# A change to a kernel

A Trainium2 kernel in raw Bass. Each change is traced through the code before it is run; then its result is given, and at the end why.

## The inputs

From the reference program:

~~~python
D_MODEL = 1024
BATCH = 1
SEQ = 1024
DEPTH = 1
MIX_WIDTH = D_MODEL
SB_HEADS = 8
SB_HEAD_DIM = 64
SB_WIDTH = SB_HEADS * SB_HEAD_DIM
SB_SCALE = SB_HEAD_DIM ** -0.5
MLA_HEADS = 4
QK_NOPE = 128
QK_ROPE = 64
V_DIM = 128
Q_LORA = 256
KV_LORA = 128
MLA_WIDTH = MLA_HEADS * V_DIM
MLA_SCALE = (QK_NOPE + QK_ROPE) ** -0.5
ROPE_BASE = 10000.0
IN_COLS = 3 * SB_WIDTH + Q_LORA + KV_LORA + QK_ROPE
D_FF = 4 * D_MODEL
BLOCK_Q = 128
NORM_EPS = 1e-6
_first_inputs = first_inputs
_narrow_inputs = first_inputs
MEM_LEN = 256
BRANCH_WIDTH = 512
N_BRANCHES = 5
GDN_HEADS = 4
GDN_HEAD_DIM = 128
GDN_CONV = 4
GDN_CHUNK = 64
CONF_WIDTH = 31
SWA_Q_HEADS = 8
SWA_KV_HEADS = 2
SWA_HEAD_DIM = 64
WINDOW = 128
REL_BUCKETS = 32
REL_MAX_DIST = 128
LRU_BLOCKS = 8
LRU_BLOCK_W = BRANCH_WIDTH // LRU_BLOCKS
LRU_CONV = 4
LRU_C = 8.0
XATTN_HEADS = 4
XATTN_HEAD_DIM = BRANCH_WIDTH // XATTN_HEADS
IN_COLS_2 = sum(SPLIT_SIZES)
_first_inputs_2 = second_inputs
def setup_inputs(seed=0):
    out = dict(first_inputs(seed))
    for name, value in second_inputs(seed + 1).items():
        if name != "x":
            out[name + "_2"] = value
    return out
def setup_inputs(seed=0):
    import zlib
    import numpy as np
    out = dict(_drawn_inputs(seed))
    spreads = {}
    factors = {'g_pre_2': 3.256,
     'g_post_2': 6.338,
     'b_in_2': 7.649,
     'a_log_2': 3.627,
     'a_dt_bias_2': 2.75,
     'a_norm_g_2': 26.596,
     'b_dw_b_2': 2.77,
     'b_ln_g_2': 29.917,
     'b_ln_b_2': 32.864,
     'c_sinks_2': 200.0,
     'rel_bias_2': 200.0,
     'd_conv_b_2': 62.376,
     'd_w_a_2': 64.0,
     'd_b_a_2': 64.0,
     'd_w_x_2': 64.0,
     'd_b_x_2': 42.896,
     'd_lambda_2': 56.408,
     'g_mem_2': 4.809,
     'd_conv_w_2': 8.0}
    for name, (base, spread) in spreads.items():
        noise = np.random.default_rng([zlib.crc32(name.encode()), seed]).standard_normal(out[name].shape)
        drawn = base * np.exp(spread * noise) if base else spread * noise
        out[name] = __import__('jax').numpy.asarray(drawn.astype(out[name].dtype))
    for name, factor in factors.items():
        out[name] = (out[name] * factor).astype(out[name].dtype)
    return out
~~~

## The kernel

This version passes the check below. Parts that the changes do not touch are left out, as marked.

~~~python
from collections import namedtuple
from contextlib import ExitStack, contextmanager
from math import pi
import numpy as np
import concourse.bass as bass
from concourse import mybir
F32 = mybir.dt.float32
I32 = mybir.dt.int32
F32R = mybir.dt.float32r
ALU = mybir.AluOpType
ACT = mybir.ActivationFunctionType
AX = mybir.AxisListType
P = 128
S = 1024
NB = S // P
D = 1024
DC = D // P
# ... lines 18 to 93 left out
class Mem:
    def __init__(self, nc):
# ... lines 96 to 100 left out
        self.res = self.at("res", A_RES, F32, DC, S)
# ... lines 102 to 125 left out
    def take_split(self, name, *shape):
        n = int(np.prod(shape))
        self.top += -self.top % 8
        parts = [self.at(f"{name}_{part}", self.top + j * n, F32R, *shape) for j, part in enumerate(("hi", "lo"))]
# ... lines 130 to 157 left out
def load_phase(nc, m, d):
# ... lines 159 to 164 left out
    with phase(nc, "params_in", "x_in", "pos_in", "reduced", "sines", "signed", "tables_out") as (
            block, params_in, x_in, pos_in, reduced, sines, signed, tables_out):
        @block.sync
        def _(sp):
# ... lines 169 to 171 left out
            sp.dma_start(m.res, d["x"].rearrange("(k p) t -> p k t", p=P)).then_inc(x_in, 16)
# ... lines 173 to 175 left out
            sp.wait_ge(x_in, 16)
# ... lines 177 to 301 left out
def gemm_phase(nc, m, w, src, kc, tiles, finish, bias=None, func=None, out=None, dst=None, tile0=0, reload=None):
# ... lines 303 to 308 left out
    with phase(nc, "weights_a", "weights_b", "w_hi", "w_lo", "product_done", "evacuated", "squared", "x_hi", "x_lo",
               "stored_a", "stored_b", "reloaded") as (
            block, weights_a, weights_b, w_hi, w_lo, product_done, evacuated, squared, x_hi, x_lo, stored_a, stored_b,
            reloaded):
        landed = (weights_a, weights_b)
# ... lines 314 to 326 left out
        def _(sp):
            def load(i, s):
                if not start(i):
                    sp.wait_ge(w_lo, 2 * i + s - 1)
                sp.dma_start(raw[:, s].rearrange("p k f -> p (k f)"), w[2 * i + s]).then_inc(landed[s], 16)
# ... lines 332 to 358 left out
        def _(act):
            def high(i, s):
                act.wait_ge(landed[s], 16 * i + 16)
# ... lines 362 to 396 left out
def rows_phase(nc, m, src, kc, w, width, tiles, out=None, dst=None):
# ... lines 398 to 400 left out
    res = dst if out is None else m.take(tiles, width)
    with phase(nc, "weights_in", "w_hi", "w_lo", "rows_done", "rows_kept", "rows_out") as (
            block, weights_in, w_hi, w_lo, rows_done, rows_kept, rows_out):
        @block.sync
        def _(sp):
            sp.dma_start(wt, w).then_inc(weights_in, 16)
            if out is not None:
                sp.wait_ge(rows_kept, tiles)
                sp.dma_start(out.rearrange("i p f -> p i f"), res).then_inc(rows_out, 16)
# ... lines 410 to 434 left out
        def _(act):
# ... lines 436 to 439 left out
            for i in range(tiles):
                act.wait_ge(rows_done, i + 1)
                act.activation(res[:, i], m.ps[:, i % 4, 0:width], ACT.Copy).then_inc(rows_kept, 1)
SB_LIM = 30.0
def woven(*lanes):
    due = [[next(lane), n, lane] for n, lane in enumerate(lanes)]
    while due:
        turn = min(due, key=lambda entry: (entry[0], entry[1]))
        at = next(turn[2], None)
        if at is None:
            due.remove(turn)
        else:
            turn[0] = at
# ... lines 453 to 475 left out
def attention_phase(nc, m, d):
# ... lines 477 to 502 left out
    N = 32
# ... lines 504 to 509 left out
    with phase(nc, "staged_a", "staged_b", "q_scaled", "z_done", "low_done", "exp_done", "ln_done", "sp_ready",
# ... lines 511 to 522 left out
        def _(sp):
# ... lines 524 to 544 left out
            woven(stick(), latent())
        @block.tensor
        def _(pe):
# ... lines 548 to 673 left out
            woven(stick(), latent())
        @block.scalar
        def _(act):
# ... lines 677 to 755 left out
            woven(stick(), latent())
# ... lines 757 to 775 left out
        def _(dve):
            def stick():
                for u in range(U + 2):
# ... lines 779 to 787 left out
                    if u >= 2 and plan.ends(u - 2):
# ... lines 789 to 791 left out
                        dve.tensor_copy(m.res[:, i, g * HALF:(g + 1) * HALF], o_ps).then_inc(o_kept, 1)
# ... lines 793 to 799 left out
            def latent():
# ... lines 801 to 837 left out
                for t in range(T + 1):
# ... lines 839 to 845 left out
                    if t >= 1:
# ... lines 847 to 849 left out
                        dve.tensor_copy(m.res[:, 4 + w // NB, w % NB * P:(w % NB + 1) * P], l_ps[:, 0:P]).then_inc(l_kept, 1)
# ... lines 851 to 857 left out
            woven(stick(), latent())
# ... lines 859 to 927 left out
    def index(self, kind, tile, half=1):
# ... lines 929 to 952 left out
def mixer_phase(nc, m, d):
# ... lines 954 to 968 left out
    res, ga, gb, acc, u = m.take(3, S), m.take(S), m.take(S), m.take(S), m.take(S + wide_pad)
    ab, ab_raw, ab_w = m.take(NB, 8), m.take(DC, 8), m.take_split("ab", DC, 8)
    sx, se, sw, sw2, sacc, sea = (m.take(NB * 4 + 4) for _ in range(6))
    merged = m.res
# ... lines 973 to 1023 left out
    with phase(nc, "weights_a", "weights_b", "w_hi", "w_lo", "unit_done", "kept_act", "kept_dve", "zeroed", "short_chain",
# ... lines 1025 to 1042 left out
            block, weights_a, weights_b, w_hi, w_lo, unit_done, kept_act, kept_dve, zeroed, short_chain,
# ... lines 1044 to 1061 left out
        landed, stored = (weights_a, weights_b), (stored_a, stored_b, stored_c)
# ... lines 1063 to 1070 left out
        def _(sp):
            def weights():
                for n, (kind, j) in enumerate(st.slots):
                    yield pace(max(st.done_at[n - 2], 0)) if n >= 2 else -10.0 + n
                    if n >= 2:
                        sp.wait_ge(w_lo, n - 1)
                    to = raw[:, n % 2]
                    if kind == "in2":
                        sp.dma_start(to, d["w_in2"][j]).then_inc(landed[n % 2], 16)
                    elif kind == "gate":
                        sp.dma_start(to, d["w_gate"][j]).then_inc(landed[n % 2], 16)
                    elif kind == "br":
                        sp.dma_start(to, d["w_br"][j // DC, j % DC // 2]).then_inc(landed[n % 2], 16)
                    else:
                        sp.dma_start(to, d["w_out"][j]).then_inc(landed[n % 2], 16)
# ... lines 1086 to 1135 left out
            def windows():
                for w in range(U):
# ... lines 1138 to 1159 left out
                    cut = slice(n * P, (n + 1) * P) if n == 0 else slice((n - 1) * P, (n + 1) * P)
                    for half in range(2):
                        sp.dma_start(wk[64 * half:64 * half + 64, n % 2, :, 0:width],
                                     d["in2"][T_CK].rearrange("(a p) t -> p a t", a=2)[:, :, cut]).then_inc(wk_in[n % 2], 16)
                    sp.dma_start(wv[:, n % 2, 0:width], d["in2"][T_CV, :, cut]).then_inc(wk_in[n % 2], 16)
# ... lines 1165 to 1212 left out
            def residual():
                yield pace(st.n_merge + 4)
                sp.wait_ge(merged_lo, DC)
                sp.dma_start(m.res, d["res"].rearrange("k p t -> p k t")).then_inc(reloaded, 16)
                sp.wait_ge(reloaded, 16)
            woven(residual(), weights(), long_stores(), memory(), delta_in(), delta_out(), band(), windows(), windows_out(), lru(),
                  conformer(), branches())
        @block.tensor
        def _(pe):
            def gemm():
                for n, unit in enumerate(st.units):
                    s = None if unit.slot is None else unit.slot % 2
                    out = gp[st.bank(n)] if unit.kind != "ab" else gp[st.bank(n)][0:8]
                    for k in range(unit.kc):
# ... lines 1227 to 1244 left out
                        else:
                            cut = slice((unit.at + k) * P, (unit.at + k + 1) * P)
                            hi, lo = ws.hi[:, s, cut], ws.lo[:, s, cut]
# ... lines 1248 to 1406 left out
            def windows():
                for w in range(U + 1):
# ... lines 1409 to 1423 left out
                    if w < U:
# ... lines 1425 to 1437 left out
                        else:
                            pe.wait_ge(wq_in, 16 * (n + 1))
                            pe.wait_ge(wk_in[n % 2], 48 * (n // 2 + 1))
                            for t in range(2):
                                for half in range(2):
                                    part = slice(64 * half, 64 * half + 64)
                                    mm = pe.matmul(pb[half][:, t * MEM:t * MEM + width], wq[part, 0, 2 * g + t],
                                                   wk[part, n % 2, g, 0:width], start=True, stop=True)
# ... lines 1446 to 1496 left out
            woven(prepare(), inverse(), scan(), windows(), lru(), memory(), decay_rates(), conformer(), gemm())
        @block.scalar
        def _(act):
            run = Tables(act)
            def gemm():
                def high(n):
                    act.wait_ge(landed[n % 2], 16 * (n // 2) + 16)
# ... lines 1504 to 1512 left out
                for n, unit in enumerate(st.units):
# ... lines 1514 to 1520 left out
                    elif unit.kind == "in2":
# ... lines 1522 to 1536 left out
                        else:
# ... lines 1538 to 1540 left out
                            run(halves(res[:, q % 3])[h], ps, ACT.Identity, bias=shift).then_inc(kept_act, 1)
                            if h == 1:
                                act.wait_ge(kept_act, st.kept_by_act(n + 1))
                                act.dma_start(d["in2"][j], res[:, q % 3]).then_inc(stored[q % 3], 16)
# ... lines 1545 to 1562 left out
            def convolved():
                for q in range(N_CONV):
# ... lines 1565 to 1567 left out
                    if j < T_DX:
                        run(res[:, q % 3], res[:, q % 3], ACT.Silu).then_inc(silu_done, 1)
                        act.wait_ge(silu_done, j + 1)
                    act.dma_start(d["in2"][j], res[:, q % 3]).then_inc(stored[q % 3], 16)
# ... lines 1572 to 1759 left out
            woven(prepare(), inverse(), scan(), windows(), lru(), memory(), decay_rates(), rates(), conformer(), convolved(),
# ... lines 1761 to 1769 left out
        def _(dve):
            def short_convs():
# ... lines 1772 to 1775 left out
                for q in range(N_CONV):
# ... lines 1777 to 1781 left out
                    for k in range(CONVK):
                        yield pace(st.index("in2", j) + 1) + 1.0 + 1.8 * k
                        xs, to = x[:, q % 2], res[:, q % 3]
# ... lines 1785 to 1985 left out
            def windows():
                for w in range(U + 2):
# ... lines 1988 to 1998 left out
                    if 1 <= w <= U:
# ... lines 2000 to 2012 left out
                        part = sc[:, r, :, 0:width]
                        dve.tensor_tensor(part, part, ri[:, r].unsqueeze(2).to_broadcast([P, 4, width]), ALU.mult).then_inc(p_scaled, 1)
# ... lines 2015 to 2063 left out
                        dve.wait_ge(y_hi, q + 1)
                        dve.tensor_tensor(y.lo[:, k], raw_y[:, q % 4], y.hi[:, k].bitcast(F32), ALU.subtract).then_inc(y_lo, 1)
            def products():
                for n, unit in enumerate(st.units):
                    if unit.kind != "br":
                        continue
                    yield pace(n + 1) + 0.2
                    b, t, h = unit.tile // DC, unit.tile % DC, unit.half
                    gate, to = halves(sg[:, t % 2])[h], halves(merged[:, t])[h]
                    gated = st.index("gate", unit.tile, h)
                    if n == st.n_in2 + 4:
                        for r in range(3):
                            dve.wait_ge(stored[r], 16 * ((len(held) + 2 - r) // 3))
                    dve.wait_ge(*kept(gated))
                    dve.wait_ge(unit_done, n + 1)
                    if b == BRANCHES[0]:
                        dve.tensor_tensor(to, gate, gp[st.bank(n)], ALU.mult).then_inc(kept_dve, 1)
                    else:
                        dve.tensor_tensor(gate, gate, gp[st.bank(n)], ALU.mult).then_inc(kept_dve, 1)
                        dve.wait_ge(*kept(n))
                        dve.tensor_tensor(to, to, gate, ALU.add).then_inc(added, 1)
            def merged_split():
                for k in range(DC):
                    yield merged_due(k) + 1.2
                    dve.wait_ge(merged_hi, k + 1)
                    dve.tensor_tensor(m.split.lo[:, k], merged[:, k], m.split.hi[:, k].bitcast(F32), ALU.subtract).then_inc(merged_lo, 1)
            woven(prepare(), inverse(), scan(), windows(), band(), lru(), memory(), decay_rates(), conformer(), short_convs(),
                  branches(), products(), merged_split(), long_convs())
A_Y = A_WORK + 6 * S
A_T = A_Y + 2 * DC * S
FeedUnit = namedtuple("FeedUnit", "kind tile half slot")
class Feed:
    def __init__(self):
        self.slots, self.units = [], []
        self.passes("o", 0)
        for part in range(FF_PARTS):
            base = part * DC
            if part == 0:
                self.slots += [("up", 0), ("up", 1)]
                s = len(self.slots) - 2
                self.units += [FeedUnit("up", t, h, s + t) for h in range(2) for t in range(2)]
            for j in range(2 if part == 0 else 0, DC):
                self.both("up", base + j)
            if part < FF_PARTS - 1:
                for j in range(DC):
                    self.both("down", base + j)
            else:
                self.passes("down", base)
        self.done_at = {u.slot: n + 1 for n, u in enumerate(self.units)}
    def passes(self, kind, base):
        for h in range(2):
            for j in range(DC):
                self.slots.append((kind, base + j))
                self.units.append(FeedUnit(kind, base + j, h, len(self.slots) - 1))
    def both(self, kind, tile):
        self.slots.append((kind, tile))
        self.units += [FeedUnit(kind, tile, h, len(self.slots) - 1) for h in range(2)]
    def index(self, kind, tile, half):
        return next(n for n, u in enumerate(self.units) if (u.kind, u.tile, u.half) == (kind, tile, half))
    def ups(self, n):
        return sum(u.kind == "up" for u in self.units[:n])
    def adds(self, n):
        return n - self.ups(n)
def feed_phase(nc, m, d, ao):
    st = Feed()
    N, RING, TICK = len(st.units), 6, 5.5
    m.clear(top=A_WORK)
    raw, ws = m.take(2, S), m.take_split("w", 2, S)
    hidden = Split(m.at("hidden_hi", A_Y, F32R, DC, S), m.at("hidden_lo", A_Y + DC * S, F32R, DC, S))
    square = m.at("hidden_plain", A_Y + DC * S, F32, DC, S)
    xn = m.split
    plain = m.at("normed_plain", A_SPLIT + DC * S, F32, DC, S)
    m.clear(top=A_T)
    tmp, sq, total = m.take(2, HALF), m.take(2, HALF), m.take(2, HALF)
    gains = m.take(DC)
    res = m.res
    free = m.at("free", A_SPLIT, F32, DC, S)
    sum_a = [total[:, 0], halves(free[:, 6])[1]]
    sum_b = [total[:, 1], halves(free[:, 7])[1]]
    root, both_roots = total[:, 0], total[:, 1]
# ... lines 2144 to 2149 stand in the diff
        return st.adds(st.index(kind, tile, half) + 1)
    def hidden_by(tile, half):
        return st.ups(st.index("up", tile, half) + 1)
    def sum_of(n):
# ... lines 2154 to 2169 stand in the diff
        def _(sp):
            def weights():
                for n, (kind, j) in enumerate(st.slots):
                    yield slot_due(n) - 6.0
                    if n >= 2:
                        sp.wait_ge(w_lo, n - 1)
                    if kind == "o":
                        source = d["w_o"][j]
                    elif kind == "up":
                        source = d["w_mlp"][j // DC * 2 * DC + j % DC]
                    else:
                        source = d["w_mlp"][j // DC * 2 * DC + DC + j % DC]
# ... lines 2182 to 2197 stand in the diff
                sp.wait_ge(spilled, 128)
            woven(weights(), residual(), spill())
        @block.tensor
        def _(pe):
            def units():
                for n, (kind, j, h, slot) in enumerate(st.units):
                    source = {"o": ao, "up": xn, "down": hidden}[kind]
                    bank = m.ps[:, n % RING]
                    for kk in range(DC):
                        yield TICK * (n + kk / DC)
                        if kk == 0:
                            pe.wait_ge(w_lo, slot + 1)
                            if n >= RING:
                                if st.units[n - RING].kind == "up":
                                    pe.wait_ge(relu_done, st.ups(n - RING + 1))
                                else:
                                    pe.wait_ge(added, st.adds(n - RING + 1))
                        if kind == "up" and j == 0:
                            if kk % 2:
                                pe.wait_ge(lo_odd, 4 * h + kk // 2 + 1)
                            else:
                                pe.wait_ge(lo_even, 4 * h + kk // 2 + 1)
                        if kind == "down" and j % DC == 0:
                            pe.wait_ge(h_lo, hidden_by(j + kk, h))
                        cut = slice(kk * P, (kk + 1) * P)
                        hi, lo = ws.hi[:, slot % 2, cut], ws.lo[:, slot % 2, cut]
                        xh, xl = halves(source.hi[:, kk])[h], halves(source.lo[:, kk])[h]
                        pe.matmul(bank, hi, xh, start=kk == 0, stop=False)
                        pe.matmul(bank, hi, xl, start=False, stop=False)
                        mm = pe.matmul(bank, lo, xh, start=False, stop=kk == DC - 1)
# ... lines 2228 to 2241 stand in the diff
                        pe.wait_ge(fin_logged, 1)
# ... lines 2243 to 2248 stand in the diff
        @block.scalar
        def _(act):
            act.preload_act_table_set(LN_EXP)
            def weights():
                for n in range(len(st.slots)):
                    yield slot_due(n) + 0.1
                    act.wait_ge(landed[n % 2], 16 * (n // 2) + 16)
                    if n >= 2:
                        act.wait_ge(unit_done, st.done_at[n - 2])
                    act.activation(ws.hi[:, n % 2], raw[:, n % 2], ACT.Copy).then_inc(w_hi, 1)
            def hidden_units():
                for n, (kind, j, h, _) in enumerate(st.units):
                    if kind != "up":
                        continue
                    u = st.ups(n)
                    yield TICK * (n + 1) + 0.0
                    act.wait_ge(unit_done, n + 1)
                    if u >= 2:
                        act.wait_ge(squared, u - 1)
                    act.activation(tmp[:, u % 2], m.ps[:, n % RING], ACT.Relu).then_inc(relu_done, 1)
# ... lines 2269 to 2275 stand in the diff
                        n = h * DC + j
                        act.wait_ge(added, added_by("o", j, h))
# ... lines 2278 to 2284 stand in the diff
                    act.activation(total[:, h], total[:, h], ACT.Exp, scale=-0.5).then_inc(mlp_rooted, 1)
                    for j in range(DC):
# ... lines 2287 to 2293 stand in the diff
                        n = h * DC + j
                        act.wait_ge(added, added_by("down", last_down + j, h))
                        if n >= 2:
                            act.wait_ge(fin_added, sum_of(n - 2))
                        act.activation(sq[:, j % 2], halves(res[:, j])[h], ACT.Square).then_inc(fin_squared, 1)
# ... lines 2299 to 2305 stand in the diff
                        act.wait_ge(u_scaled, DC)
                    act.activation(root, a_ps, ACT.Ln, bias=m.c(C_EPS, 1), scale=1.0 / D).then_inc(fin_logged, 1)
                    act.wait_ge(fin_logged, h + 1)
                    if h == 0:
                        act.wait_ge(sums_done, 2)
# ... lines 2311 to 2326 stand in the diff
                for n in range(len(st.slots)):
                    yield slot_due(n) + 1.3
                    pool.wait_ge(w_hi, n + 1)
                    pool.tensor_tensor(ws.lo[:, n % 2], raw[:, n % 2], ws.hi[:, n % 2].bitcast(F32), ALU.subtract).then_inc(w_lo, 1)
            def low():
                for h in range(2):
                    for j in range(1, DC, 2):
                        yield o_end[h] + 6.7 + 1.1 * j
                        pool.wait_ge(mlp_hi, h * DC + j + 1)
                        pool.tensor_tensor(halves(xn.lo[:, j])[h], halves(plain[:, j])[h], halves(xn.hi[:, j])[h].bitcast(F32),
# ... lines 2337 to 2343 stand in the diff
            woven(low(), weights())
        @block.vector
        def _(dve):
            dve.tensor_tensor(gains, m.p("final_g", 0, 8), m.p("pre_g", 0, 8), ALU.mult).then_inc(gains_ready, 1)
            def adds():
                for n, (kind, j, h, _) in enumerate(st.units):
                    if kind == "up":
# ... lines 2351 to 2358 stand in the diff
                for n, (kind, j, h, _) in enumerate(st.units):
                    if kind != "up":
                        continue
                    u = st.ups(n)
                    part = halves(square[:, j % DC])[h]
                    yield TICK * (n + 1) + 0.9
                    dve.wait_ge(relu_done, u + 1)
                    dve.tensor_tensor(part, tmp[:, u % 2], tmp[:, u % 2], ALU.mult).then_inc(squared, 1)
                    yield TICK * (n + 1) + 2.4
# ... lines 2368 to 2374 stand in the diff
                        dve.wait_ge(mlp_squared, h * DC + j + 1)
# ... lines 2376 to 2381 stand in the diff
                            dve.wait_ge(mlp_rooted, h + 1)
                        dve.scalar_tensor_tensor(halves(plain[:, j])[h], halves(res[:, j])[h], m.p("mlp_g", j), total[:, h],
                                                 ALU.mult, ALU.mult).then_inc(mlp_scaled, 1)
                        if j % 2:
# ... lines 2386 to 2392 stand in the diff
                        n = h * DC + j
                        if n == 1:
                            dve.wait_ge(mlp_scaled, 2 * DC)
                        dve.wait_ge(fin_squared, n + 1)
                        if j >= 2:
                            dve.wait_ge(fin_added, h * (DC - 1) + j - 1)
                        dve.tensor_tensor(sum_a[h], sq[:, 0] if j == 1 else sum_a[h], sq[:, j % 2], ALU.add).then_inc(fin_added, 1)
                        dve.wait_ge(pre_squared, n + 1)
# ... lines 2401 to 2419 stand in the diff
                            dve.wait_ge(u_hi, h * DC + j)
# ... lines 2421 to 2431 stand in the diff
    norm_phase(nc, m, m.act, m.act, m.p("post_g", 0, 8), DC, (m.take(2, S), m.take(S)), residual=m.res, out=d["out"])
SCRATCH = {
    "rope": (2, P, S), "in1": (13, P, S), "v_sb": (NB, P, BW), "k_rope": (ROPE, S), "q_rope": (2 * P, S),
    "mla_q": (MLA_H, P, S), "mla_k": (MLA_H, P, S), "mla_v": (NB, P, BW),
"in2": (N_IN2, P, S), "band": (8, P, 384), "res": (DC, P, S), "mem_k": (BT, P, MEM), "mem_v": (MEM // P, P, BW), "y": (NBR * BT, P, S),
}
def first_block(nc, m, d):
    load_phase(nc, m, d)
    m.clear(top=A_WORK)
    norm_phase(nc, m, m.res, m.split, m.p("attn_g", 0, 8), DC, (m.take(2, S), m.take(S)))
    m.clear(top=A_WORK)
    gemm_phase(nc, m, d["w_in1"], m.split, DC, 13, "store", out=d["in1"])
    m.clear(top=A_WORK)
    rows_phase(nc, m, m.split, DC, d["w_v1"], BW, NB, d["v_sb"])
    attention_phase(nc, m, d)
    m.clear(top=A_WORK, end=A_Y)
    scratch = (m.take(2, S), m.take(S))
    ao = Split(m.at("attended_hi", A_Y, F32R, DC, S), m.at("attended_lo", A_Y + DC * S, F32R, DC, S))
    norm_phase(nc, m, m.res[:, 0:4], ao[:, 0:4], m.p("sb_g", 0, 4), 4, scratch)
    norm_phase(nc, m, m.res[:, 4:8], ao[:, 4:8], m.p("mla_g", 0, 4), 4, scratch)
    feed_phase(nc, m, d, ao)
def program(nc, d):
    for name, shape in SCRATCH.items():
        d[name] = nc.dram_tensor("scratch_" + name, shape, F32).ap()
    m = Mem(nc)
    first_block(nc, m, d)
    second_block(nc, m, d)
def layout(inp):
    g = {k: np.asarray(v) for k, v in inp.items()}
    def tiles(w):
        k, n = w.shape
        return np.ascontiguousarray(w.reshape(k // P, P, n // P, P).transpose(2, 1, 0, 3).reshape(n // P, P, k))
    def rows(w):
        k, n = w.shape
        return np.ascontiguousarray(w.reshape(k // P, P, n).transpose(1, 0, 2))
    def cols(v):
        return v.reshape(-1, P).T
    def swap(w):
        k, n = w.shape
        return w.reshape(k, n // ROPE, 2, ROPE // 2)[:, :, ::-1].reshape(k, n)
    w_in, w_qb, w_kvb = g["w_in"][0], g["w_q_b"][0], g["w_kv_b"][0]
    kr = w_in[:, 1920:1984]
    qb = w_qb.reshape(Q_LORA, MLA_H, NOPE + ROPE)
    qr = qb[:, :, NOPE:].reshape(Q_LORA, MLA_H * ROPE)
    kvb = w_kvb.reshape(KV_LORA, MLA_H, 2 * P)
    out = {
        "x": np.ascontiguousarray(g["x"][0].T),
        "positions": g["positions"],
        "w_in1": tiles(np.concatenate([w_in[:, 0:1024], w_in[:, 1536:1920], kr, kr, swap(kr), swap(kr)], 1)),
        "w_v1": rows(w_in[:, 1024:1536]),
        "w_qn": tiles(qb[:, :, :NOPE].reshape(Q_LORA, -1)),
        "w_qr": tiles(np.concatenate([qr, swap(qr)], 1)),
        "w_kn": tiles(kvb[:, :, :P].reshape(KV_LORA, -1)),
        "w_vm": rows(np.ascontiguousarray(kvb[:, :, P:]).reshape(KV_LORA, -1)),
        "w_o": tiles(g["w_o"][0]),
        "w_mlp": np.concatenate([tiles(part) for up_down in zip(np.split(g["w_up"][0], FF_PARTS, axis=1),
                                                                np.split(g["w_down"][0], FF_PARTS, axis=0))
                                 for part in up_down]),
    }
    w2, b2 = g["w_in_2"][0], g["b_in_2"][0]
    off = np.cumsum([0, 1536, 512, 4, 4, 1024, 512, 512, 256, 512, 512, 512, 512, 512, 5120])
    (qkv, az, be, al, glu, bz, cq, ckv, cz, dx, dz, eq, ez, gate) = [(off[n], off[n + 1]) for n in range(14)]
    def pick(a):
        halves_of = [a[..., lo:lo + BW].reshape(a.shape[:-1] + (BT, P)) for lo in (glu[0], glu[0] + BW)]
        pairs = np.stack(halves_of, -2).reshape(a.shape[:-1] + (2 * BW,))
        part = [a[..., qkv[0]:qkv[1]], a[..., dx[0]:dx[1]], pairs]
        part += [a[..., lo:hi] for lo, hi in (cq, ckv, eq, az, bz, cz, dz, ez)]
        return np.concatenate(part, -1)
    wbr = g["w_br_2"][0]
    def diagonal(w):
        t = np.zeros((BT, P, P), w.dtype)
        for n in range(BT):
            t[n, :64, :64] = w[2 * n]
            t[n, 64:, 64:] = w[2 * n + 1]
        return np.ascontiguousarray(t.transpose(1, 0, 2))
    def taps(w):
        k, c = w.shape
        return w.T.reshape(c // P, P, k).transpose(1, 0, 2).reshape(P, -1)
    def spread(v):
        return np.broadcast_to(v.reshape(1, -1), (P, v.size))
# ... lines 2512 to 2553 left out
~~~

## The check

Each version is built for the chip and then run in the instruction-level simulator with its race detector on. The run must end, and the outputs must be finite and agree with the reference within bounds. A version can fail by a data race, a semaphore race, a deadlock, NaN or inf, wrong values, a read of memory that it has not written, or a refusal by the build. The simulator fills memory that was never written with NaN and refuses most reads of bytes that still belong to an earlier tile.

## Change 1, to the kernel above

~~~diff
--- before.py
+++ after.py
@@ -2144,6 +2144,7 @@
     n_ps, a_ps, b_ps = m.ps[:, 6], m.ps[:, 6], m.ps[:, 7]
     first_up = st.index("up", 0, 0)
     last_down = (FF_PARTS - 1) * DC
+    calm = (2.2, 1.1)
     o_end = [TICK * (DC * (h + 1)) for h in range(2)]
     d_end = [TICK * (st.index("down", last_down + DC - 1, h) + 1) for h in range(2)]
     def added_by(kind, tile, half):
@@ -2154,16 +2155,16 @@
         h, j = n // DC, n % DC
         return h * (DC - 1) + max(j, 1)
     with phase(nc, "weights_a", "weights_b", "w_hi", "w_lo", "unit_done", "relu_done", "squared", "h_hi", "h_lo", "added",
-               "x_first", "x_second", "mlp_squared", "mlp_added", "mlp_summed", "mlp_logged", "mlp_rooted", "mlp_scaled",
+               "x_a", "x_b", "x_c", "x_d", "mlp_squared", "mlp_added", "mlp_summed", "mlp_logged", "mlp_rooted", "mlp_scaled",
                "mlp_hi", "lo_even", "lo_odd", "gains_ready", "fin_squared", "pre_squared", "fin_added", "pre_added",
                "sums_done", "fin_logged", "fin_inverse", "fin_rooted", "pre_sum", "pre_logged", "pre_rooted", "roots_ready",
                "u_scaled", "u_hi", "u_even", "u_odd", "res_ready", "spilled") as (
             block, weights_a, weights_b, w_hi, w_lo, unit_done, relu_done, squared, h_hi, h_lo, added,
-            x_first, x_second, mlp_squared, mlp_added, mlp_summed, mlp_logged, mlp_rooted, mlp_scaled,
+            x_a, x_b, x_c, x_d, mlp_squared, mlp_added, mlp_summed, mlp_logged, mlp_rooted, mlp_scaled,
             mlp_hi, lo_even, lo_odd, gains_ready, fin_squared, pre_squared, fin_added, pre_added,
             sums_done, fin_logged, fin_inverse, fin_rooted, pre_sum, pre_logged, pre_rooted, roots_ready,
             u_scaled, u_hi, u_even, u_odd, res_ready, spilled):
-        landed, x_in = (weights_a, weights_b), (x_first, x_second)
+        landed, x_in = (weights_a, weights_b), (x_a, x_b, x_c, x_d)
         def slot_due(n):
             return TICK * st.done_at[n - 2] if n >= 2 else -4.0 + n
         @block.sync
@@ -2182,16 +2183,18 @@
                     sp.dma_start(raw[:, n % 2], source).then_inc(landed[n % 2], 16)
             def residual():
                 for h in range(2):
-                    yield -2.0 + 30.0 * h
                     cut = slice(h * HALF, (h + 1) * HALF)
-                    for part in range(2):
-                        sp.dma_start(res[:, 4 * part:4 * part + 4, cut],
-                                     d["x"][4 * part * P:4 * (part + 1) * P, cut].rearrange("(k p) t -> p k t", p=P)).then_inc(x_in[h], 16)
+                    for j in range(DC):
+                        yield TICK * (h * DC + j) - 7.5
+                        n = h * DC + j
+                        if n >= 4:
+                            sp.wait_ge(x_in[n % 4], 16 * (n // 4))
+                        sp.dma_start(res[:, j, cut], d["x"][j * P:(j + 1) * P, cut]).then_inc(x_in[n % 4], 16)
             def spill():
                 for h in range(2):
                     cut = slice(h * HALF, (h + 1) * HALF)
                     for part in range(4):
-                        yield d_end[h] + 24.0 + 1.4 * part
+                        yield d_end[h] + 14.0 + calm[h] * (DC + 1.2 * part)
                         sp.wait_ge(res_ready, DC * h + 2 * part + 2)
                         sp.dma_start(d["res"][2 * part:2 * part + 2, :, cut].rearrange("k p t -> p k t"),
                                      res[:, 2 * part:2 * part + 2, cut]).then_inc(spilled, 16)
@@ -2228,14 +2231,14 @@
                     mm.then_inc(unit_done, 1)
             def mlp_norm():
                 for h in range(2):
-                    yield o_end[h] + (6.0 if h == 0 else 3.0)
+                    yield o_end[h] + 3.0
                     pe.wait_ge(mlp_added, (DC - 1) * (h + 1))
                     if h:
                         pe.wait_ge(mlp_logged, 1)
                     pe.matmul(n_ps, m.c(C_ONE), total[:, h], start=True, stop=True).then_inc(mlp_summed, 1)
             def last_norms():
                 for h in range(2):
-                    yield d_end[h] + 5.0
+                    yield d_end[h] + 4.0
                     if h == 0:
                         pe.wait_ge(mlp_logged, 2)
                     else:
@@ -2243,6 +2246,7 @@
                         pe.wait_ge(pre_sum, 1)
                     pe.wait_ge(fin_added, (DC - 1) * (h + 1))
                     pe.matmul(a_ps, m.c(C_ONE), sum_a[h], start=True, stop=True).then_inc(sums_done, 1)
+                    yield d_end[h] + 4.6
                     pe.wait_ge(pre_added, (DC - 1) * (h + 1))
                     pe.matmul(b_ps, m.c(C_ONE), sum_b[h], start=True, stop=True).then_inc(sums_done, 1)
             woven(units(), mlp_norm(), last_norms())
@@ -2269,7 +2273,7 @@
                     yield TICK * (n + 1) + 1.6
                     act.wait_ge(squared, u + 1)
                     act.activation(halves(hidden.hi[:, j % DC])[h], halves(square[:, j % DC])[h], ACT.Copy).then_inc(h_hi, 1)
-            def mlp_norm():
+            def mlp_sums():
                 for h in range(2):
                     for j in range(DC):
                         yield o_end[h] - TICK * (DC - 1 - j) + 1.0
@@ -2278,7 +2282,9 @@
                         if n >= 2:
                             act.wait_ge(mlp_added, sum_of(n - 2))
                         act.activation(sq[:, j % 2], halves(res[:, j])[h], ACT.Square).then_inc(mlp_squared, 1)
-                    yield o_end[h] + (6.4 if h == 0 else 3.4)
+            def mlp_roots():
+                for h in range(2):
+                    yield o_end[h] + 3.4
                     act.wait_ge(mlp_summed, h + 1)
                     act.activation(total[:, h], n_ps, ACT.Ln, bias=m.c(C_EPS, 1), scale=1.0 / D).then_inc(mlp_logged, 1)
                     act.wait_ge(mlp_logged, h + 1)
@@ -2287,7 +2293,7 @@
                         yield o_end[h] + 6.0 + 1.1 * j
                         act.wait_ge(mlp_scaled, h * DC + j + 1)
                         act.activation(halves(xn.hi[:, j])[h], halves(plain[:, j])[h], ACT.Copy).then_inc(mlp_hi, 1)
-            def last_norms():
+            def last_sums():
                 for h in range(2):
                     for j in range(DC):
                         yield d_end[h] - TICK * (DC - 1 - j) + 1.0
@@ -2299,7 +2305,9 @@
                         if n >= 2:
                             act.wait_ge(pre_added, sum_of(n - 2))
                         act.activation(tmp[:, j % 2], halves(res[:, j])[h], ACT.Square, scale=m.p("final_g", j)).then_inc(pre_squared, 1)
-                    yield d_end[h] + 6.0
+            def last_roots():
+                for h in range(2):
+                    yield d_end[h] + 4.8
                     act.wait_ge(sums_done, 2 * h + 1)
                     if h:
                         act.wait_ge(res_ready, DC)
@@ -2311,16 +2319,16 @@
                     act.activation(both_roots, root, ACT.Exp, scale=-1.0).then_inc(fin_inverse, 1)
                     act.wait_ge(fin_inverse, h + 1)
                     act.activation(root, root, ACT.Exp, scale=-0.5).then_inc(fin_rooted, 1)
-                    yield d_end[h] + 9.0
+                    yield d_end[h] + 7.8
                     act.wait_ge(pre_sum, h + 1)
                     act.activation(both_roots, both_roots, ACT.Ln, bias=m.c(C_EPS, 1), scale=1.0 / D).then_inc(pre_logged, 1)
                     act.wait_ge(pre_logged, h + 1)
                     act.activation(both_roots, both_roots, ACT.Exp, scale=-0.5).then_inc(pre_rooted, 1)
                     for j in range(DC):
-                        yield d_end[h] + 12.0 + 1.1 * j
+                        yield d_end[h] + 10.8 + calm[h] * j
                         act.wait_ge(u_scaled, h * DC + j + 1)
                         act.activation(halves(xn.hi[:, j])[h], halves(plain[:, j])[h], ACT.Copy).then_inc(u_hi, 1)
-            woven(hidden_units(), weights(), mlp_norm(), last_norms())
+            woven(hidden_units(), weights(), mlp_sums(), mlp_roots(), last_sums(), last_roots())
         @block.gpsimd
         def _(pool):
             def weights():
@@ -2337,7 +2345,7 @@
                                            ALU.subtract).then_inc(lo_odd, 1)
                 for h in range(2):
                     for j in range(1, DC, 2):
-                        yield d_end[h] + 12.7 + 1.1 * j
+                        yield d_end[h] + 11.5 + calm[h] * j
                         pool.wait_ge(u_hi, h * DC + j + 1)
                         pool.tensor_tensor(halves(xn.lo[:, j])[h], halves(plain[:, j])[h], halves(xn.hi[:, j])[h].bitcast(F32),
                                            ALU.subtract).then_inc(u_odd, 1)
@@ -2351,8 +2359,8 @@
                         continue
                     yield TICK * (n + 1) + 0.1
                     dve.wait_ge(unit_done, n + 1)
-                    if n in (0, DC):
-                        dve.wait_ge(x_in[h], 32)
+                    if kind == "o":
+                        dve.wait_ge(x_in[n % 4], 16 * (n // 4 + 1))
                     part = halves(res[:, j % DC])[h]
                     dve.tensor_tensor(part, m.ps[:, n % RING], part, ALU.add).then_inc(added, 1)
             def hidden_units():
@@ -2368,7 +2376,7 @@
                     dve.wait_ge(h_hi, u + 1)
                     dve.tensor_tensor(halves(hidden.lo[:, j % DC])[h], part, halves(hidden.hi[:, j % DC])[h].bitcast(F32),
                                       ALU.subtract).then_inc(h_lo, 1)
-            def mlp_norm():
+            def mlp_sums():
                 for h in range(2):
                     for j in range(1, DC):
                         yield o_end[h] - TICK * (DC - 1 - j) + 1.8
@@ -2376,6 +2384,8 @@
                         if j >= 2:
                             dve.wait_ge(mlp_added, h * (DC - 1) + j - 1)
                         dve.tensor_tensor(total[:, h], sq[:, 0] if j == 1 else total[:, h], sq[:, j % 2], ALU.add).then_inc(mlp_added, 1)
+            def mlp_scales():
+                for h in range(2):
                     for j in range(DC):
                         yield o_end[h] + 5.4 + 1.1 * j
                         if j == 0:
@@ -2386,7 +2396,7 @@
                             dve.wait_ge(mlp_hi, h * DC + j)
                             dve.tensor_tensor(halves(xn.lo[:, j - 1])[h], halves(plain[:, j - 1])[h],
                                               halves(xn.hi[:, j - 1])[h].bitcast(F32), ALU.subtract).then_inc(lo_even, 1)
-            def last_norms():
+            def last_sums():
                 for h in range(2):
                     for j in range(1, DC):
                         yield d_end[h] - TICK * (DC - 1 - j) + 1.8
@@ -2401,19 +2411,21 @@
                         if j >= 2:
                             dve.wait_ge(pre_added, h * (DC - 1) + j - 1)
                         dve.tensor_tensor(sum_b[h], tmp[:, 0] if j == 1 else sum_b[h], tmp[:, j % 2], ALU.add).then_inc(pre_added, 1)
-                    yield d_end[h] + 7.5
+            def last_roots():
+                for h in range(2):
+                    yield d_end[h] + 7.0
                     dve.wait_ge(fin_inverse, h + 1)
                     dve.wait_ge(sums_done, 2 * h + 2)
                     dve.tensor_tensor(both_roots, b_ps, both_roots, ALU.mult).then_inc(pre_sum, 1)
                     dve.wait_ge(fin_rooted, h + 1)
                     dve.wait_ge(pre_rooted, h + 1)
-                    yield d_end[h] + 10.4
+                    yield d_end[h] + 9.4
                     dve.tensor_tensor(both_roots, both_roots, root, ALU.mult).then_inc(roots_ready, 1)
                     dve.wait_ge(roots_ready, h + 1)
                     if h == 0:
                         dve.wait_ge(gains_ready, 1)
                     for j in range(DC):
-                        yield d_end[h] + 11.4 + 1.1 * j
+                        yield d_end[h] + 10.2 + calm[h] * j
                         dve.scalar_tensor_tensor(halves(plain[:, j])[h], halves(res[:, j])[h], gains[:, j:j + 1], both_roots,
                                                  ALU.mult, ALU.mult).then_inc(u_scaled, 1)
                         if j % 2:
@@ -2421,11 +2433,11 @@
                             dve.tensor_tensor(halves(xn.lo[:, j - 1])[h], halves(plain[:, j - 1])[h],
                                               halves(xn.hi[:, j - 1])[h].bitcast(F32), ALU.subtract).then_inc(u_even, 1)
                     for j in range(DC):
-                        yield d_end[h] + 21.0 + 0.7 * j
+                        yield d_end[h] + 10.2 + calm[h] * (DC + 0.6 * j)
                         part = halves(res[:, j])[h]
                         dve.wait_ge(u_scaled, h * DC + j + 1)
                         dve.scalar_tensor_tensor(part, part, m.p("final_g", j), root, ALU.mult, ALU.mult).then_inc(res_ready, 1)
-            woven(adds(), hidden_units(), mlp_norm(), last_norms())
+            woven(adds(), hidden_units(), mlp_sums(), mlp_scales(), last_sums(), last_roots())
 def second_block(nc, m, d):
     mixer_phase(nc, m, d)
     m.clear(top=A_WORK, end=A_ACT)
~~~

### Trace

1. Hunks, in order.
   - Adds the tuple `calm`.
   - Replaces `x_first, x_second` by `x_a..x_d`; `x_in` has 4 entries.
   - SP `residual` issues 16 DMAs of [128, 512] into `res`, and the spill times move.
   - PE: `mlp_norm` goes to +3.0 for both h; `last_norms` goes to +4.0, with a new yield at +4.6 before the `b_ps` matmul.
   - ACT: `mlp_norm` becomes `mlp_sums`/`mlp_roots`, and `last_norms` becomes `last_sums`/`last_roots`. These touch `sq`, `tmp`, `total`, bank 6, and `xn.hi`.
   - Pool: the final `low` is re-timed.
   - DVE: per-tile x waits for "o" units, lanes split likewise, scale loops re-timed.

2. Residual loads. Trip n=0 yields at -7.5, has no wait, and increments `x_in[0]` to 16. Trip n=4 runs `sp.wait_ge(x_in[0], 16)`, then brings it to 32. Trip n=15 waits `x_in[3]` ≥ 48 and ends at 64. DVE waits `16 * (n // 4 + 1)`: n=0 needs 16, n=4 needs 32, n=15 needs 64. The first 16 units are "o" with h outer and j inner, so unit n equals the DMA's `h * DC + j`. Could two DMAs fill one count together? The Trainium skill's DMA page warns of exactly that and asks for one semaphore per transfer in flight. The SP wait allows one DMA in flight per semaphore, so each multiple of 16 belongs to one transfer. Shapes are [128, 512] on both sides, and all 16 loads are awaited by DVE.

3. Timeline constants. Units: 16 "o", then, taking `FF_PARTS` = 4 (D_FF/D), 128 more, so N=144. `o_end` = 44, 88; `d_end` = 136*5.5 = 748 and 792. `woven` emits in time order within each engine, so if every wait's producer carries a smaller time than its consumer, no cycle can form. That is the test for the split lanes.

4. First norm, h=0 against the h=1 sums. ACT squares h=0 at 6.5..45, roots at 47.4, `mlp_hi` at 50.0+1.1j, and h=1 squares at 50.5, 56, 61.5.
   - PE sums at 47 and needs `mlp_added` 7 (DVE 45.8).
   - ACT 47.4 needs `mlp_summed` 1 (47).
   - DVE scale j=0 at 49.4 needs `mlp_rooted` (47.4). DVE j=1 at 50.5 needs `mlp_hi` 1 (50.0); j=7 at 57.1 needs 7 (56.6).
   - ACT 50.5 square n=8 needs `added` 9 (DVE 49.6) and `mlp_added` 6.
   - ACT 56.0 needs `added` 10 (55.1) and `mlp_added` 7.
   - DVE 56.8 needs `mlp_squared` 10 (56.0).
   
   Every producer is earlier.

5. Does the early h=1 sum destroy something that h=0 still uses? `sq[:, 0]` at n=8 was last read by the j=6 add, and `sum_of(6)` = 6 guards it. n=9 waits 7, and n=10 waits `sum_of(8)` = 8, the add that reads both slots. The sum goes into `total[:, 1]`, while the h=0 scale reads `total[:, 0]`. Bank 6 is rewritten for h=1 only after `pe.wait_ge(mlp_logged, 1)`. These are disjoint or guarded.

6. The scale used to follow the sums in its own lane. Does it still know that `res` and `total` are final? `mlp_rooted` h+1 follows ACT's wait on `mlp_summed`, which follows PE's wait on `mlp_added` 7(h+1). That follows every square and therefore every `added` of the half, so the chain covers it.

7. First norm, h=1. PE at 91 sits inside unit 16, whose low-part waits are for h=0, ready near 59. ACT 91.4, DVE scale 93.4; hidden relu 93.5 needs `unit_done` 17 (92.8); DVE square 94.4; ACT `h_hi` 95.1. PE unit 18 begins at 99 and needs `lo_even` 5 (DVE 94.5); its kk=6 at 103.1 needs the one emitted at 101.1. The order holds.

8. Last norm, h=0 roots against h=1 sums.
   - PE at 752 needs `fin_added` 7 (749.8); at 752.6 it needs `pre_added` 7.
   - Unit 136 kk=7 at 752.8 finishes it.
   - ACT 752.8 needs `sums_done` 1 and 2; ACT weights 753.6 need `unit_done` 137.
   - DVE add 136 is at 753.6, and ACT square n=8 at 754.5 needs it.
   - DVE 755.0 needs `fin_inverse`, then writes `pre_sum` and blocks on `pre_rooted`. ACT supplies that at 755.8, so the producer is later than the consumer's segment here.

9. The exception in step 8 needs following by hand. Between 752.8 and 755.8 ACT has only the weights item at 753.6 and the square at 754.5. They need PE's unit 136 and DVE's add at 753.6, both before DVE's block. ACT at 755.8 needs `pre_sum`, incremented before DVE's wait on `pre_rooted`. Pool and PE items of that time need nothing later from DVE. For h=1 (799.0 against 799.8) the last square at 793 is past. Both halves get through.

10. h=0 scaling, spaced 2.2. DVE 758.2+2.2j, ACT `u_hi` 758.8+2.2j, Pool 759.5+2.2j. DVE j=1 at 760.4 needs `u_hi` 1 (758.8); j=7 at 773.6 needs 7 (772.0). ACT squares between them: 760 needs add 137 (759.1), and 771 needs add 139 (770.1) and `sum_of(9)` = 8 (760.8). Pool at 761.7 needs `u_hi` 2 (761.0). Weights for unit n: Pool at 5.5(n-1)+1.3 precedes PE at 5.5n. For h=1, spaced 1.1, DVE 802.2+1.1j follows `u_hi` at 801.7+1.1j. No cycle appears.

11. Aliases in the last norm. `root` and `both_roots` are `total[:, 0]` and `total[:, 1]`, which are also `sum_a[0]` and `sum_b[0]`. Would h=1 sums overwrite the roots still in use? They go to half 1 of `free[:, 6]` and `free[:, 7]`, that is `xn.hi` tiles 6 and 7. The h=0 `u_hi` writes touch half 0, and `plain` lies in the low region at `A_SPLIT + DC * S`. The PE "up" reads ended before the down units whose `unit_done` DVE awaited. When h=1 `u_hi` overwrites the sums, `sums_done` 4 lies behind `u_scaled`.

12. `root` rewritten for h=1: ACT waits `res_ready` 8 and `u_scaled` 8. DVE makes the former at 775.8..785.0, before ACT's 796.8. Banks 6 and 7 for h=1: PE waits `fin_logged` 1 and `pre_sum` 1, the reads of a and b. `tmp` and `sq` at n=8 and n=9 wait counts 6 and 7. `total` first reused: DVE at n=1 waits `mlp_scaled` 16.

13. Spill: SP at 779.6, 782.2, 784.9, 787.5 waits `res_ready` 2, 4, 6, 8; counts 2 and 8 are made at 777.1 and 785.0. SP's last weight load is at 775, ahead of the spills. Eight DMAs give 128, the final wait. There are two more semaphores.

14. Weighing. The riskiest new access is the h=1 sum work running amid the h=0 roots and scaling. The `sum_of(n - 2)` waits, the separate sum buffers and `act.wait_ge(res_ready, DC)` close it. The per-tile residual is closed by the SP wait on `x_in[n % 4]`. No fault was found, so the version should pass.

Verdict before the run: it passes the check (chance of passing: 92 in 100).

### Result

The version passed the check. It also gave the right result on a Trainium2 chip.

## Why change 1 passed

A near version failed with a semaphore race:

~~~text
SemaphoreRace: DVE (I-9317) waits for semaphore $110 x_first_4255 >= 16, which can be met by SP (I-4261) (incremented it to 16) and also by SP (I-4268) (incremented it to 64): on hardware the wait may pass after either.
~~~

From that version to this one:

~~~diff
--- before.py
+++ after.py
@@ -2156,14 +2156,14 @@
         return h * (DC - 1) + max(j, 1)
     with phase(nc, "weights_a", "weights_b", "w_hi", "w_lo", "unit_done", "relu_done", "squared", "h_hi", "h_lo", "added",
-               "x_first", "x_second", "mlp_squared", "mlp_added", "mlp_summed", "mlp_logged", "mlp_rooted", "mlp_scaled",
+               "x_a", "x_b", "x_c", "x_d", "mlp_squared", "mlp_added", "mlp_summed", "mlp_logged", "mlp_rooted", "mlp_scaled",
                "mlp_hi", "lo_even", "lo_odd", "gains_ready", "fin_squared", "pre_squared", "fin_added", "pre_added",
                "sums_done", "fin_logged", "fin_inverse", "fin_rooted", "pre_sum", "pre_logged", "pre_rooted", "roots_ready",
                "u_scaled", "u_hi", "u_even", "u_odd", "res_ready", "spilled") as (
             block, weights_a, weights_b, w_hi, w_lo, unit_done, relu_done, squared, h_hi, h_lo, added,
-            x_first, x_second, mlp_squared, mlp_added, mlp_summed, mlp_logged, mlp_rooted, mlp_scaled,
+            x_a, x_b, x_c, x_d, mlp_squared, mlp_added, mlp_summed, mlp_logged, mlp_rooted, mlp_scaled,
             mlp_hi, lo_even, lo_odd, gains_ready, fin_squared, pre_squared, fin_added, pre_added,
             sums_done, fin_logged, fin_inverse, fin_rooted, pre_sum, pre_logged, pre_rooted, roots_ready,
             u_scaled, u_hi, u_even, u_odd, res_ready, spilled):
-        landed, x_in = (weights_a, weights_b), (x_first, x_second)
+        landed, x_in = (weights_a, weights_b), (x_a, x_b, x_c, x_d)
         def slot_due(n):
             return TICK * st.done_at[n - 2] if n >= 2 else -4.0 + n
@@ -2187,5 +2187,8 @@
                     for j in range(DC):
                         yield TICK * (h * DC + j) - 7.5
-                        sp.dma_start(res[:, j, cut], d["x"][j * P:(j + 1) * P, cut]).then_inc(x_in[h], 16)
+                        n = h * DC + j
+                        if n >= 4:
+                            sp.wait_ge(x_in[n % 4], 16 * (n // 4))
+                        sp.dma_start(res[:, j, cut], d["x"][j * P:(j + 1) * P, cut]).then_inc(x_in[n % 4], 16)
             def spill():
                 for h in range(2):
@@ -2358,5 +2361,5 @@
                     dve.wait_ge(unit_done, n + 1)
                     if kind == "o":
-                        dve.wait_ge(x_in[h], 16 * (j + 1))
+                        dve.wait_ge(x_in[n % 4], 16 * (n // 4 + 1))
                     part = halves(res[:, j % DC])[h]
                     dve.tensor_tensor(part, m.ps[:, n % RING], part, ALU.add).then_inc(added, 1)
~~~

The weak spot is the count that tells DVE which `res` tile has landed. The residual is now one load per tile, and DVE consumes tiles singly. The near version put eight loads of a half on `x_in[h]` and waited `16 * (j + 1)`. Its message says the wait for `x_first` >= 16 can be met by SP I-4261, which brought it to 16, and by I-4268, which brought it to 64: likely tile 0's load and the fourth, not ordered with each other.

The rule is stated by the Trainium skill's DMA page and agrees with the message: engines finish independently, so increments of two transfers in flight on one semaphore can fill one count. A count proves that data landed only when each increment that it leaves out is ordered after the wait or after the increments that it counts.

Here `if n >= 4: sp.wait_ge(x_in[n % 4], 16 * (n // 4))` stands before each reuse. Loads 0, 4, 8, 12 on `x_a` are therefore serial, and 16, 32, 48, 64 each belong to one load. DVE waits `16 * (n // 4 + 1)`, the matching value. Four loads may still be in flight, on four semaphores.

The kernel before the change shared `x_in[h]` between two loads, but waited once for 32, their total.

The split lanes hold because cross-engine producers stand earlier in their streams, or, for `pre_rooted`, DVE increments `pre_sum` before it blocks.

The trace in hindsight. The forecast was right. Step 2 decided it, closing the very race of the near run with the SP wait. Recounted: 16 loads with final counts of 64, `d_end` 748 and 792, `u_hi` 7 at 772.0 against DVE 773.6, `res_ready` 8 at 785.0, and the spill total 128 agree with the printed lines. Step 3 guessed `FF_PARTS` = 4, whose value is not printed. Step 11 rests on the left-out layout for `free` being `xn.hi`. The passes in simulator and on chip leave no deadlock or wrong value seen from either; other schedules are not run.

To carry over. When a bulk DMA wait is split into per-tile waits, check that each increment that an awaited count leaves out is ordered after the wait or after the increments that it counts: for example, rotate semaphores, and have the issuer wait for the previous full count before reusing one.
